# A change to a kernel

A Trainium2 kernel in raw Bass. Each change is traced through the code before it is run; then its result is given, and at the end why.

## The inputs

From the reference program:

~~~python
D_MODEL = 1024
BATCH = 1
SEQ = 1024
DEPTH = 1
DEC_BATCH = 1
DEC_SEQ = 64
PAST_LEN = 512
CHUNK = 64
Q_BLOCK = 128
D_LRU = 1024
N_LRU_HEADS = 8
LRU_HEAD = D_LRU // N_LRU_HEADS
CONV_W = 4
LRU_C = 8.0
N_HEADS = 8
N_KV_HEADS = 2
HEAD_DIM = 128
GROUP = N_HEADS // N_KV_HEADS
D_ATT = N_HEADS * HEAD_DIM
KV_DIM = N_KV_HEADS * HEAD_DIM
N_IDX_HEADS = 8
IDX_DIM = 64
TOPK_MAX = 256
D_MIX = D_LRU + D_ATT
IN_SPLITS = (D_LRU, D_LRU, D_ATT, KV_DIM, KV_DIM, D_ATT, N_IDX_HEADS * IDX_DIM, IDX_DIM, N_IDX_HEADS)
IN_OFFSETS = (1024, 2048, 3072, 3328, 3584, 4608, 5120, 5184)
D_IN = 5192
EPS = 1e-6
kernel_name = "hybrid_rglru_dsa_stream_step"
_drawn_inputs = setup_inputs
def setup_inputs(seed: int = 0) -> dict:
    key = jax.random.key(seed)
    ks = jax.random.split(key, 24)
    f32 = jnp.float32
    nrm = lambda k, s, sc: jax.random.normal(k, s, f32) * sc
    u = jax.random.uniform(ks[20], (DEPTH, D_LRU), f32, 0.9, 0.999)
    p = u ** (1.0 / LRU_C)
    lru_lambda = jnp.log(p) - jnp.log1p(-p)
    return {
        "x_prompt": nrm(ks[0], (BATCH, SEQ, D_MODEL), 1.0),
        "x_sample": nrm(ks[1], (DEC_BATCH, DEC_SEQ, D_MODEL), 1.0),
        "c_prompt": nrm(ks[2], (BATCH, D_MODEL), 1.0),
        "c_sample": nrm(ks[3], (DEC_BATCH, D_MODEL), 1.0),
        "cache_k": nrm(ks[4], (DEPTH, DEC_BATCH, PAST_LEN, N_KV_HEADS, HEAD_DIM), 1.0),
        "cache_v": nrm(ks[5], (DEPTH, DEC_BATCH, PAST_LEN, N_KV_HEADS, HEAD_DIM), 1.0),
        "cache_idx_k": nrm(ks[6], (DEPTH, DEC_BATCH, PAST_LEN, IDX_DIM), 1.0),
        "state_lru_h": nrm(ks[7], (DEPTH, DEC_BATCH, D_LRU), 0.5),
        "state_conv": nrm(ks[8], (DEPTH, DEC_BATCH, CONV_W - 1, D_LRU), 1.0),
        "w_mod": nrm(ks[9], (DEPTH, D_MODEL, 3 * D_MODEL), 0.5 * D_MODEL ** -0.5),
        "b_mod": nrm(ks[10], (DEPTH, 3 * D_MODEL), 0.02),
        "g_norm": 1.0 + nrm(ks[11], (DEPTH, D_MODEL), 0.02),
        "w_in": nrm(ks[12], (DEPTH, D_MODEL, D_IN), D_MODEL ** -0.5),
        "conv_w": nrm(ks[13], (DEPTH, CONV_W, D_LRU), CONV_W ** -0.5),
        "conv_b": nrm(ks[14], (DEPTH, D_LRU), 0.02),
        "w_r": nrm(ks[15], (DEPTH, N_LRU_HEADS, LRU_HEAD, LRU_HEAD), LRU_HEAD ** -0.5),
        "b_r": nrm(ks[16], (DEPTH, N_LRU_HEADS, LRU_HEAD), 0.02),
        "w_i": nrm(ks[17], (DEPTH, N_LRU_HEADS, LRU_HEAD, LRU_HEAD), LRU_HEAD ** -0.5),
        "b_i": nrm(ks[18], (DEPTH, N_LRU_HEADS, LRU_HEAD), 0.02),
        "lru_lambda": lru_lambda,
        "g_a": 1.0 + nrm(ks[19], (DEPTH, D_LRU), 0.02),
        "g_b": 1.0 + nrm(ks[21], (DEPTH, D_ATT), 0.02),
        "w_out": nrm(ks[22], (DEPTH, D_MIX, D_MODEL), D_MIX ** -0.5),
        "g_final": 1.0 + nrm(ks[23], (D_MODEL,), 0.02),
    }
def setup_inputs(seed=0):
    import zlib
    import numpy as np
    out = dict(_drawn_inputs(seed))
    spreads = {}
    factors = {'g_norm': 2.771, 'b_r': 8.0, 'b_i': 7.042, 'g_a': 8.0, 'g_b': 8.0, 'g_final': 2.902}
    for name, (base, spread) in spreads.items():
        noise = np.random.default_rng([zlib.crc32(name.encode()), seed]).standard_normal(out[name].shape)
        drawn = base * np.exp(spread * noise) if base else spread * noise
        out[name] = __import__('jax').numpy.asarray(drawn.astype(out[name].dtype))
    for name, factor in factors.items():
        out[name] = (out[name] * factor).astype(out[name].dtype)
    return out
~~~

## The kernel

This version passes the check below. Parts that the changes do not touch are left out, as marked.

~~~python
import concourse.bass as bass
import concourse.mybir as mybir
import numpy as np
from concourse.alu_op_type import AluOpType as ALU
# ... lines 5 to 10 stand in the diff
KT = D // P
T_PROMPT = 1024
T_SAMPLE = 64
S0 = T_PROMPT + 4
TP = S0 + T_SAMPLE
NCH = 3
CH = TP // NCH
CHUNK = 64
PAST = 512
NKEY = T_PROMPT + PAST + T_SAMPLE
NH, NKV, GROUP = 8, 2, 4
IDX = 64
# ... lines 23 to 29 stand in the diff
NT = 9
ROUND_ONE_TILES = (7, 6, 5, 4, 3, 2)
XA, ZA, QQ, KK, VV, ZB, IQ, IK = 0, 1024, 2048, 3072, 3328, 3584, 4608, 5120
V_SHIFT, V_SCALE, V_GATE, V_GN, V_CW, V_CB, V_LAM, V_BR, V_BI, V_GA, V_GB, V_H0, V_SC, V_DECAY, NVEC = (
    0, 8, 16, 24, 32, 64, 72, 80, 88, 96, 104, 112, 120, 144, 160)
J_IQ, J_Q, J_K, J_V, J_LRU, J_ZB, J_END = 1, 5, 13, 15, 17, 33, 41
S_LRU, S_ZB = 17, 49
SETS_PER_STEP = 4
def tile_at(i):
    return (i * P, P) if i < NT - 1 else (S0, T_SAMPLE)
def keys_of(i):
    return (0, P * (i + 1)) if i < NT - 1 else (T_PROMPT, PAST + T_SAMPLE)
def pieces_of(i):
    n = keys_of(i)[1]
# ... lines 44 to 46 left out
def score_at(i):
    if i == NT - 1:
        return sum(P * (t + 1) for t in range(2, 8))
    return sum(P * (t + 1) for t in range(2, i))
def bias_at(i):
    return sum(P * (t + 1) for t in range(min(i, NT - 1)))
SCORES = score_at(NT - 1) + PAST + T_SAMPLE
BIASES = bias_at(NT - 1) + PAST + T_SAMPLE
INDEX_TILES = (7, 6, 5, 4, 3, 2, 8)
POOL_TILES = (3, 8)
def index_units():
    parts = [[(i, h, p) for i in INDEX_TILES if (i in POOL_TILES) == pool for h in range(NH)
              for p in range(len(pieces_of(i)))] for pool in (False, True)]
    spread = [((n + 0.5) / len(part), unit) for part in parts for n, unit in enumerate(part)]
    return [unit for _, unit in sorted(spread)]
INDEX_UNITS = index_units()
def units_before(u):
    pool = INDEX_UNITS[u][0] in POOL_TILES
    return sum((i in POOL_TILES) == pool for i, _, _ in INDEX_UNITS[:u])
POOL_UNITS = sum(i in POOL_TILES for i, _, _ in INDEX_UNITS)
DVE_UNITS = len(INDEX_UNITS) - POOL_UNITS
# ... lines 68 to 72 left out
SMALL_PASS = PASSES.index((1, 0))
def key_tiles(i):
    k0, n = keys_of(i)
    return [(k0 + P * t, min(P, n - P * t)) for t in range((n + P - 1) // P)]
OUT_ORDER = [(0, 0), (1, 0), (2, 0), (3, 0), (0, 1), (1, 1)]
# ... lines 78 to 84 left out
def attention_order():
    steps = [("head", u) for u in range(GROUP)] + [("turn", 0)]
    x = fills = 0
    def fill(n):
        nonlocal fills
        for _ in range(min(n, INSIDE * KT - fills)):
# ... lines 91 to 95 left out
    for a, (i, g) in enumerate(PASSES):
# ... lines 97 to 124 left out
TURNS = [(a, t) for a, (i, g) in enumerate(PASSES) for t in range(len(key_tiles(i)))]
TURN_BANK_USERS = [step for step in attention_order() if step[0] in ("turn", "row")]
def turn_bank(kind, n):
    return 4 + TURN_BANK_USERS.index((kind, n)) % 2
def turn_bank_user_before(kind, n):
    r = TURN_BANK_USERS.index((kind, n))
    return TURN_BANK_USERS[r - 2] if r >= 2 else None
MOD_CHUNKS = 8
MOD_CH = 2 * D // MOD_CHUNKS
DVE_CHUNKS = (3, 4)
PE_CHUNKS = tuple(m for m in range(MOD_CHUNKS) if m not in DVE_CHUNKS)
DVE_COLS = slice(MOD_CH * DVE_CHUNKS[0], MOD_CH * (DVE_CHUNKS[-1] + 1))
# ... lines 137 to 153 stand in the diff
    base = (nc.sbuf_base + 31) // 32 * 32
    def at(name, shape, dt, off):
        return nc.alloc_sbuf_tensor_at(name, shape, dt, offset=off)
    def nbytes(shape, dt):
        n = 2 if dt == BF16 else 4
        for s in shape[1:]:
            n *= s
        return (n + 31) // 32 * 32
    class Zone:
        def __init__(self, start):
            self.start = self.end = start
        def take(self, name, shape, dt):
            t = at(name, shape, dt, self.end)
            self.end += nbytes(shape, dt)
            assert self.end <= nc.sbuf_usable_end, (name, self.end)
            return t
    keep = Zone(base)
    ident = keep.take("ident", [P, P], F32)
    ones = keep.take("ones", [P, P], F32)
    vec = keep.take("vec", [P, NVEC], F32)
    mod = keep.take("mod", [P, 16, 2], F32)
    shiftscale = keep.take("shiftscale", [P, KT, 2], F32)
    gate_cols = keep.take("gate_cols", [P, KT, 2], F32)
    silc = keep.take("silc", [P, KT, 2], F32)
    craw = keep.take("craw", [P, 2, KT], F32)
    conv_cols = keep.take("conv_cols", [P, NVEC // 8], F32)
    gate_cols_now = keep.take("gate_cols_now", [P, NVEC // 8], F32)
    soft = keep.take("soft", [P, 4, KT], F32)
    ssq = keep.take("ssq", [P, 3, NT], F32)
    norm_v = keep.take("norm_v", [P, NT], F32)
    norm_q = keep.take("norm_q", [P, NT], F32)
    norm_t = keep.take("norm_t", [P, NT], F32)
# ... lines 186 to 193 stand in the diff
    zone_scores = keep.end
    scores = keep.take("scores", [P, SCORES], F32)
    zone_h = keep.end
    zh = Zone(zone_h)
    h_hi = zh.take("h_hi", [P, KT, TP], F32R)
    h_lo = zh.take("h_lo", [P, KT, TP], F32R)
    z = Zone(zone_scores)
    x_diags = z.take("x_diags", [P, NT, P], F32)
    mod_rows = z.take("mod_rows", [P, 2 * D], F32)
    mod_acc = z.take("mod_acc", [P, 2, MOD_CH * len(DVE_CHUNKS)], F32)
    w_mod_raw = at("w_mod_raw", [P, KT, 2 * D], F32, zone_h)
    zone_w = zh.end
    zw = Zone(zone_w)
    w_raw = zw.take("w_raw", [P, 2, KT, P], F32)
    zone_wsplit = zw.end
    w_hi = zw.take("w_hi", [P, 2, KT, P], F32R)
    w_lo = zw.take("w_lo", [P, 2, KT, P], F32R)
    zone_s = zw.end
    zs = Zone(zone_s)
    stage = zs.take("stage", [P, 2, TP], F32)
    zone_x = zs.end
    z = Zone(zone_x)
    x_in = z.take("x_in", [P, NT, D], F32)
    x_t = z.take("x_t", [P, KT, TP], F32)
    vrows = z.take("vrows", [P, 2, P], F32)
    z = Zone(zone_x)
    iq_parts = z.take("iq_parts", [P, NH, TP], F32R)
# ... lines 221 to 227 left out
    padded = z.take("padded", [P, TP + 4], F32)
    conv = z.take("conv", [P, TP], F32)
    conv_hi = z.take("conv_hi", [P, TP], F32R)
    conv_lo = z.take("conv_lo", [P, TP], F32R)
    gate_r = z.take("gate_r", [P, TP], F32)
    gate_i = z.take("gate_i", [P, TP], F32)
    decay_t = z.take("decay_t", [P, TP], F32)
    tanh_t = z.take("tanh_t", [P, TP], F32)
    mult = z.take("mult", [P, TP], F32)
    hidden = z.take("hidden", [P, TP], F32)
    silu_z = z.take("silu_z", [P, TP], F32)
    y_a = z.take("y_a", [P, TP], F32)
# ... lines 240 to 247 stand in the diff
    v_hi = zx.take("v_hi", [P, 13, NKV * P], F32R)
    v_lo = zx.take("v_lo", [P, 13, NKV * P], F32R)
    zone_kv = zx.end
    z = Zone(zone_kv)
    k_raw = z.take("k_raw", [P, NKV, NKEY], F32)
    v_raw = at("v_raw", [P, 13, NKV * P], F32, zone_kv)
    z = Zone(max(z.end, zone_kv + nbytes([P, 13, 256], F32)))
# ... lines 255 to 261 left out
    zone_bias = z.end
    bias = z.take("bias", [P, BIASES], BF16)
# ... lines 264 to 268 left out
    probs_a = z.take("probs_a", [P, 4, D], F32)
    o_norm = z.take("o_norm", [P, 512], F32)
    probs_c = at("probs_c", [P, 8, 2 * P], F32, zone_scores)
    probs_b = at("probs_b", [P, 4, D], F32, zone_wsplit)
    z = Zone(zone_h)
    woa_hi = z.take("woa_hi", [P, KT, D], F32R)
    woa_lo = z.take("woa_lo", [P, KT, D], F32R)
    zone_pt = z.end
    pt_hi = z.take("pt_hi", [P, 2, 512], F32R)
    wo_raw = at("wo_raw", [P, 2, D], F32, zone_w)
    z = Zone(zone_x)
    wob_hi = z.take("wob_hi", [P, KT, D], F32R)
    wob_raw = at("wob_raw", [P, KT, D], F32, z.end)
    wob_lo = z.take("wob_lo", [P, KT, D], F32R)
    gf_rows = z.take("gf_rows", [P, D], F32)
    z = Zone(zone_bias + nbytes([P, bias_at(2)], BF16))
    acc = [z.take("acc0", [P, D], F32), z.take("acc1", [P, D], F32), at("acc2", [P, D], F32, zone_pt)]
    x_res = at("x_res", [P, 2, D], F32, zone_w)
    y_fin = at("y_fin", [P, 2, D], F32, zone_s)
# ... lines 288 to 291 left out
    gate_rows = z.take("gate_rows", [P, 2, D], F32)
    y_raw = z.take("y_raw", [P, 2, KT, P], F32)
    ps = nc.alloc_psum_tensor("ps", [P, 8, 512], F32)
    q_s = nc.dram_tensor("q_scratch", [NH, P, TP], F32, kind="Internal").ap()
    k_s = nc.dram_tensor("k_scratch", [NKV, P, TP], F32, kind="Internal").ap()
    zb_s = nc.dram_tensor("zb_scratch", [NH, P, TP], F32, kind="Internal").ap()
    y_s = nc.dram_tensor("y_scratch", [2, KT, P, TP], F32, kind="Internal").ap()
# ... lines 299 to 301 left out
    def f32(ap):
        return ap.bitcast(F32)
# ... lines 304 to 350 left out
    index_added = sem("index_added")
    pool_added = sem("pool_added")
    masked = sem("masked")
    select = sem("select")
# ... lines 355 to 357 left out
    kv_out = [sem(f"kv_out{i}") for i in range(2)]
# ... lines 359 to 375 left out
    ya_out = sem("ya_out")
# ... lines 377 to 394 left out
    bias_done = sem("bias_done")
# ... lines 396 to 440 left out
    with block:
        @block.sync
        def _(sp):
            def load_w(j, col, width=P):
# ... lines 445 to 448 left out
                sp.dma_start(w_raw[:, slot, :, 0:width], w_in[:, :, bass.ds(col, width)]).then_inc(w_landed[slot], 16)
# ... lines 450 to 454 left out
            def load_mod(m):
                cols = slice(MOD_CH * m, MOD_CH * (m + 1))
                sp.dma_start(w_mod_raw[:, :, cols], w_mod[:, :, cols]).then_inc(wmod_in[m], 16)
# ... lines 458 to 488 left out
            sp.dma_start(a["ik_sample"].rearrange("l b t d -> (l b t) d"),
                         ikw_rows[0:T_SAMPLE, 8, 0:IDX]).then_inc(ik_out, 16)
            load_w(J_Q, QQ)
            load_w(J_Q + 1, QQ + P)
            def store_q(j, head, slot):
                sp.wait_ge(set_read, 3 * j + 3)
                sp.dma_start(q_s[bass.ds(head, 1)].rearrange("h p t -> (h p) t"), stage[:, slot, :]).then_inc(staged[slot], 16)
# ... lines 496 to 504 left out
            for m in range(4):
# ... lines 506 to 512 left out
                if m >= 1:
                    sp.wait_ge(kv_read, 3 * m)
                    sp.dma_start(kv_dst[m - 1][0], kv_rows[:, (m - 1) % 2, 0:8, :]).then_inc(kv_out[(m - 1) % 2], 16)
                    sp.dma_start(kv_dst[m - 1][1], kv_rows[0:T_SAMPLE, (m - 1) % 2, 8, :]).then_inc(kv_out[(m - 1) % 2], 16)
            def load_gates(i):
                sp.dma_start(gw_raw[:, 0, :], a["w_r"][0, bass.ds(i, 1)].rearrange("h i j -> (h i) j")).then_inc(gw_in, 16)
                sp.dma_start(gw_raw[:, 1, :], a["w_i"][0, bass.ds(i, 1)].rearrange("h i j -> (h i) j")).then_inc(gw_in, 16)
            sp.wait_ge(index_added, DVE_UNITS)
# ... lines 521 to 524 left out
            sp.dma_start(kv_dst[3][0], kv_rows[:, 1, 0:8, :]).then_inc(kv_out[1], 16)
            sp.dma_start(kv_dst[3][1], kv_rows[0:T_SAMPLE, 1, 8, :]).then_inc(kv_out[1], 16)
            def load_gate_block(i):
                if not isinstance(i, int) or i > 0:
                    sp.wait_ge(gate_ready, i)
                sp.dma_start(wg_raw[:, :, :], w_mod[:, :, bass.ds(i * P + 2 * D, P)]).then_inc(wg_in, 16)
            def store_ya(i):
                sp.wait_ge(lru, i * 7 + 8)
                sp.dma_start(y_s[0, bass.ds(i, 1)].rearrange("h p t -> (h p) t"), y_a[:, :]).then_inc(ya_out, 16)
# ... lines 534 to 536 left out
            def lru_step(i, col_xa, col_za):
                load_w(i * 2 + (J_LRU + 4), col_xa)
                load_w(i * 2 + (J_LRU + 5), col_za)
                sp.wait_ge(gw_lo_done, i + 1)
                load_gates(i + 1)
                load_gate_block(i + 1)
                store_ya(i)
# ... lines 544 to 552 left out
            def load_keys():
                sp.wait_ge(v_lo_done, 2)
                for g in range(NKV):
                    sp.dma_start(k_raw[:, g, 0:T_PROMPT], k_s[g, :, 0:T_PROMPT]).then_inc(k_in, 16)
                    sp.dma_start(k_raw[:, g, T_PROMPT + PAST:], k_s[g, :, S0:]).then_inc(k_in, 16)
            def load_values():
                sp.wait_ge(ya_out, 129)
# ... lines 560 to 562 left out
                sp.wait_ge(kv_out[0], 64)
                sp.wait_ge(kv_out[1], 64)
# ... lines 565 to 619 left out
            def load_y(e):
                t, half = OUT_ORDER[e]
# ... lines 622 to 624 left out
                sp.dma_start(y_raw[:, e % 2, :, 0:rows_], y_s[half, :, :, t0:t0 + rows_].rearrange("k p t -> p k t")).then_inc(y_in[e % 2], 16)
# ... lines 626 to 671 left out
            sp.dma_start(gf_rows[:, :], a["g_final"].rearrange("(b d) -> b d", b=1).broadcast_to([P, D])).then_inc(gf_in, 16)
# ... lines 673 to 686 left out
            sp.wait_ge(kv_out[0], 64)
            sp.wait_ge(kv_out[1], 64)
# ... lines 689 to 692 left out
        def _(pool):
# ... lines 694 to 697 left out
            pool.memset(ones[:, :], 1.0).then_inc(const_done, 1)
            pool.memset(x_t[:, :, T_PROMPT:S0], 0.0).then_inc(const_done, 1)
# ... lines 700 to 712 left out
            for u, (i, h, p_) in enumerate(INDEX_UNITS):
# ... lines 714 to 726 left out
                else:
                    pool.tensor_tensor(r, r, weights, ALU.mult).then_inc(pool_added, 1)
                    pool.wait_ge(pool_added, 2 * v + 1)
                    pool.tensor_tensor(out, out, r, ALU.add).then_inc(pool_added, 1)
# ... lines 731 to 745 left out
            def square_hidden(i):
# ... lines 747 to 749 left out
                pool.tensor_tensor(hsq[:, :], hsq[:, :], mult[:, :], ALU.add).then_inc(hsq_step, 1)
# ... lines 751 to 763 left out
            def scale_zb(m):
                slot = (J_ZB + m) % 2
                pool.wait_ge(set_read, 3 * (S_ZB + m) + 3 if m else 3 * (S_ZB - 2) + 3)
                pool.tensor_tensor(stage[:, slot, :], stage[:, slot, :],
                                   vec[:, V_GB + m:V_GB + m + 1].broadcast_to([P, TP]), ALU.mult).then_inc(zb_scaled, 1)
# ... lines 769 to 779 left out
            for m in range(1, KT):
# ... lines 781 to 783 left out
                if m == 3:
# ... lines 785 to 787 left out
                    pool.tensor_tensor(v_lo[0:T_SAMPLE, 12, :], v_raw[0:T_SAMPLE, 12, :],
                                       f32(v_hi[0:T_SAMPLE, 12, :]), ALU.subtract).then_inc(v_lo_done, 1)
# ... lines 790 to 801 left out
            for kind, n in attention_order():
# ... lines 803 to 813 left out
                elif kind == "out":
                    t0, r = tile_at(PASSES[n][0])
                    pool.wait_ge(o_sq_done, n + 1)
                    pool.tensor_tensor(o_sq[:, 0:2 * r], o_sq[:, 0:2 * r], o_sq[:, 2 * r:4 * r], ALU.add).then_inc(osum, 1)
                    pool.wait_ge(osum, 3 * n + 2)
                    pool.tensor_tensor(o_sq[:, 0:r], o_sq[:, 0:r], o_sq[:, r:2 * r], ALU.add).then_inc(osum, 1)
                    pool.wait_ge(osum, 3 * n + 3)
                    pool.tensor_tensor(hsq[:, t0:t0 + r], hsq[:, t0:t0 + r], o_sq[:, 0:r], ALU.add).then_inc(osum, 1)
# ... lines 822 to 824 left out
        def _(act):
# ... lines 826 to 828 left out
            def square_x(i):
# ... lines 830 to 833 left out
                nc.scalar.activation(stage[0:n, i % 2, 0:D], x_in[0:n, i, :], ACT.Square,
                                     accum_out=ssq[0:n, 0, i:i + 1]).then_inc(sq_done, 1)
            def root(n, rows_=P, cols=slice(0, NT)):
                act.wait_ge(rs_step, 6 * n + 1)
                nc.scalar.activation(norm_q[0:rows_, cols], norm_v[0:rows_, cols], ACT.Sqrt).then_inc(rs_sqrt, 1)
# ... lines 839 to 854 left out
            nc.scalar.activation(soft[:, 0, :], vec[:, V_LAM:V_LAM + 8], ACT.Abs).then_inc(soft_act, 1)
            act.wait_ge(soft_act, 1)
            nc.scalar.activation(soft[:, 0, :], soft[:, 0, :], ACT.Exp, scale=-1.0).then_inc(soft_act, 1)
# ... lines 858 to 888 left out
            nc.scalar.activation(ikw_rows[0:T_SAMPLE, 8, :], ps[0:T_SAMPLE, 7, 216:288], ACT.Copy).then_inc(ik_read, 1)
# ... lines 890 to 897 left out
            for u, (i, h, p_) in enumerate(INDEX_UNITS):
# ... lines 899 to 906 left out
                else:
                    dst = relu[0:rows_, v % 3, 0:n]
                    if v >= 3:
                        act.wait_ge(index_added, v - 2)
# ... lines 911 to 927 left out
            def read_rows(m):
                slot = m % 2
                if m == 0:
                    act.wait_ge(ik_out, 32)
                    act.wait_ge(index_added, DVE_UNITS)
                    act.wait_ge(pool_added, 2 * POOL_UNITS)
                if m >= 2:
                    act.wait_ge(kv_out[slot], 32)
# ... lines 936 to 942 left out
                nc.scalar.activation(kv_rows[0:T_SAMPLE, slot, 8, :], ps[0:T_SAMPLE, 6, 0:P], ACT.Copy).then_inc(kv_read, 1)
# ... lines 944 to 986 left out
            def lru_step(i, last):
                s0 = i * SETS_PER_STEP + (S_LRU + 1)
                read_set.parity = (S_LRU + 1) % 2
                split_w((J_LRU + 1) % 2, i + ((J_LRU + 3) // 2 + 1), s0 * 3 + 3)
                take_cols(gate_cols_now, i).then_inc(gate_cols_done, 1)
                act.wait_ge(lru, i * 7 + 1)
                read_set(s0, silu_z[:, :], ACT.Silu)
                if last:
                    read_zb(0, s0 + 1)
                else:
                    read_xa(i + 1, s0 + 1)
                act.wait_ge(gate_cols_done, i + 1)
                read_set(s0 + 2, gate_r[:, :], ACT.Sigmoid, bias=gcol(V_BR))
                read_set(s0 + 3, gate_i[:, :], ACT.Sigmoid, bias=gcol(V_BI))
                split_w(J_LRU % 2, i + ((J_LRU + 4) // 2 + 1), s0 * 3 + 6)
                act.wait_ge(set_read, s0 * 3 + 9)
                nc.scalar.activation(tanh_t[:, :], gate_r[:, :], ACT.Tanh, scale=gcol(V_DECAY))
                nc.scalar.activation(decay_t[:, :], gate_r[:, :], ACT.Exp, scale=gcol(V_DECAY + 8)).then_inc(decays, 1)
                act.wait_ge(decays, i * 2 + 1)
                act.wait_ge(hsq_step, i * 2 + 1)
                nc.scalar.activation(mult[:, :], decay_t[:, :], ACT.Square).then_inc(decays, 1)
                if not last:
                    first_tap(i + 1)
                act.wait_ge(mult_sq, i + 1)
                nc.scalar.activation(mult[:, :], mult[:, :], ACT.Sqrt).then_inc(mult_done, 1)
                if not last:
                    round_conv(i + 1)
# ... lines 1014 to 1032 left out
            def exponentials(n):
# ... lines 1034 to 1037 left out
                nc.scalar.activation(w, w, ACT.Exp, bias=small[0:rows_, 0, n % 8:n % 8 + 1], scale=-1.0,
                                     accum_out=small[0:rows_, 2, n % 8:n % 8 + 1]).then_inc(exp_done, 1)
# ... lines 1040 to 1047 left out
            for m in range(1, KT - 1):
# ... lines 1049 to 1051 left out
                if m == 3:
                    act.wait_ge(v_in, 48)
                    nc.scalar.activation(v_hi[:, 0:12, :], v_raw[:, 0:12, :], ACT.Copy).then_inc(v_hi_done, 1)
                    nc.scalar.activation(v_hi[0:T_SAMPLE, 12, :], v_raw[0:T_SAMPLE, 12, :], ACT.Copy).then_inc(v_hi_done, 1)
                if m == 4:
                    act.wait_ge(ssa_ready, 1)
                    nc.scalar.activation(ssq[:, 1, 0:8], ps[:, 6, 0:16:2], ACT.Copy).then_inc(ssa_read, 1)
                    nc.scalar.activation(ssq[0:T_SAMPLE, 1, 8:9], ps[0:T_SAMPLE, 6, 16:17], ACT.Copy).then_inc(ssa_read, 1)
                    act.wait_ge(lasts_ready, 1)
                    nc.scalar.activation(lasts_t[:, :], ps[0:64, 7, 0:P], ACT.Copy).then_inc(lasts_read, 1)
                if m == 5:
                    act.wait_ge(k_in, 64)
                    for g in range(NKV):
                        act.wait_ge(ck_t, g + 1)
                        nc.scalar.activation(k_raw[:, g, T_PROMPT:T_PROMPT + PAST], ps[:, 6 + g, :], ACT.Copy).then_inc(ck_read, 1)
# ... lines 1067 to 1159 left out
            for t in range(NT):
                rows_ = tile_at(t)[1]
                act.wait_ge(out_step, 3 * t + 3)
                nc.scalar.activation(acc[t % 3][0:rows_, :], y_fin[0:rows_, t % 2, :], ACT.Square,
                                     accum_out=ssq[0:rows_, 0, t:t + 1]).then_inc(fin_sq, 1)
# ... lines 1165 to 1170 left out
        def _(pe):
# ... lines 1172 to 1210 left out
            for m in dve_blocks:
                for b in range(2):
                    cols = slice(P * m - DVE_COLS.start, P * (m + 1) - DVE_COLS.start)
# ... lines 1214 to 1219 left out
            def project(j, s, slot, width=P, first=False):
                pe.wait_ge(w_lo_done, j + 1)
                for c in range(NCH):
# ... lines 1223 to 1225 left out
                    for k in range(KT):
                        cols = slice(CH * c, CH * (c + 1))
# ... lines 1228 to 1234 left out
            for k in range(KT):
                if k in POOL_LOW:
                    pe.wait_ge(h_lo_pool, POOL_LOW.index(k) + 1)
                else:
                    pe.wait_ge(h_lo_done, k + 1 - sum(q < k for q in POOL_LOW))
                for j in range(2):
                    width = (72, P)[j]
                    for c in range(NCH):
                        cols = slice(CH * c, CH * (c + 1))
# ... lines 1244 to 1267 left out
            for u, (i, h, p_) in enumerate(INDEX_UNITS):
# ... lines 1269 to 1278 left out
                if q_step_after(u):
                    b, c, k = q_step_after(u)
                    j, cols = J_Q + b, slice(CH * c, CH * (c + 1))
# ... lines 1282 to 1292 left out
            def turn_rows(m):
                slot = (J_K + m) % 2
                pe.wait_ge(set_read, 3 * (J_K + m) + 3)
                for part, tiles in enumerate((range(0, 4), range(4, 8), (8,))):
                    bank = (6, 7, 6)[part]
                    if part < 2:
                        if m >= 1:
                            pe.wait_ge(kv_read, 3 * m)
                        else:
                            pe.wait_ge(relu_done, len(INDEX_UNITS))
# ... lines 1303 to 1316 left out
            def lru_step(i):
                s0 = i * SETS_PER_STEP + (S_LRU + 1)
                project.parity = (S_LRU + 1) % 2
                project(i * 2 + (J_LRU + 1), s0, (J_LRU + 1) % 2)
                project(i * 2 + (J_LRU + 2), s0 + 1, J_LRU % 2)
                pe.wait_ge(conv_lo_done, i + 1)
                pe.wait_ge(gw_lo_done, i + 1)
                for q in range(2):
                    for c in range(NCH):
                        pe.wait_ge(set_read, s0 * 3 + (3 * q + c + 1))
                        cols = slice(CH * c, CH * (c + 1))
                        split3(0, gw_hi[:, q, :], gw_lo[:, q, :], conv_hi[:, cols], conv_lo[:, cols],
                               ps[:, 3 * project.parity + c, 0:CH], True, True).then_inc(set_ready, 1)
                    project.parity = 1 - project.parity
                pe.wait_ge(wg_in, i * 16 + 16)
                for k in range(KT):
                    x = nc.tensor.matmul(ps[:, 7, bass.ds(i * 2, 2)], wg_raw[:, k, :], silc[:, k, :],
                                         start=(k == 0), stop=(k == KT - 1))
                x.then_inc(gate_ready, 1)
# ... lines 1336 to 1349 left out
            nc.tensor.transpose(ps[0:64, 7, 0:P], lasts[:, :, :].rearrange("p v b -> p (v b)"), ident[:, :]).then_inc(lasts_ready, 1)
# ... lines 1351 to 1358 left out
            def out_step_of(e, k):
                t, half = OUT_ORDER[e]
# ... lines 1361 to 1363 left out
                for q in range(2):
                    cols = slice(512 * q, 512 * (q + 1))
# ... lines 1366 to 1378 left out
            def logits_of(n):
# ... lines 1380 to 1388 left out
                for q in range((keys + 511) // 512):
                    off, w = 512 * q, min(512, keys - 512 * q)
                    cols = slice(k0 + off, k0 + off + w)
# ... lines 1392 to 1395 left out
            for c in range(NCH):
                pe.wait_ge(set_read, 3 * (S_ZB + 7) + c + 1 - 6)
                cols = slice(CH * c, CH * (c + 1))
# ... lines 1399 to 1410 left out
            for kind, n in attention_order():
# ... lines 1412 to 1435 left out
                elif kind == "mix":
# ... lines 1437 to 1446 left out
                    kt, cols = key // P, slice(P * g, P * (g + 1))
# ... lines 1448 to 1488 left out
            for e in range(4, 2 * NT):
# ... lines 1490 to 1492 left out
                else:
                    t, half = OUT_ORDER[e - 4]
# ... lines 1495 to 1500 left out
        def _(dve):
# ... lines 1502 to 1504 left out
            V.tensor_copy(vec[:, 0:V_DECAY], ps[:, 5, 0:V_DECAY]).then_inc(vec_done, 1)
            dve.wait_ge(vec_done, 1)
            def inv_rms(n, src, dst, rows_=P, cols=slice(0, NT)):
                v, q, t = norm_v[0:rows_, cols], norm_q[0:rows_, cols], norm_t[0:rows_, cols]
                src, dst = src[0:rows_, cols], dst[0:rows_, cols]
                V.tensor_scalar(v, src, 1.0 / D, EPS, ALU.mult, ALU.add).then_inc(rs_step, 1)
# ... lines 1511 to 1517 left out
                V.tensor_scalar(t, t, -0.5, 1.5, ALU.mult, ALU.add).then_inc(rs_step, 1)
# ... lines 1519 to 1535 left out
            inv_rms(1, ssq[:, 0, :], rstd[:, 0, :], P, slice(len(EARLY_TILES), NT))
# ... lines 1537 to 1541 left out
            def soft_next(ins):
                steps[0] += 1
                ins.then_inc(soft_step, 1)
                dve.wait_ge(soft_step, steps[0])
            e_, s_, q_, p_ = (soft[:, n, :] for n in range(4))
            soft_next(V.tensor_scalar(s_, e_, 2.0, None, ALU.add))
# ... lines 1548 to 1551 left out
            for d in (13, 11, 9, 7, 5, 3):
                soft_next(V.scalar_tensor_tensor(p_, p_, 1.0 / d, q_, ALU.add, ALU.mult))
            soft_next(V.scalar_tensor_tensor(p_, p_, 1.0, s_, ALU.add, ALU.mult))
            soft_next(V.tensor_scalar(q_, vec[:, V_LAM:V_LAM + 8], -1.0, 0.0, ALU.mult, ALU.max))
            soft_next(V.scalar_tensor_tensor(p_, p_, 2.0, q_, ALU.mult, ALU.add))
            soft_next(V.tensor_scalar(vec[:, V_DECAY:V_DECAY + 8], p_, 8.0, None, ALU.mult))
            soft_next(V.tensor_scalar(vec[:, V_DECAY + 8:V_DECAY + 16], p_, -8.0, None, ALU.mult))
            for m in DVE_CHUNKS:
                dve.wait_ge(wmod_in[m], 16)
            for k in range(KT):
                for b in range(2):
                    if k == 0:
                        x = V.tensor_scalar(mod_acc[:, b, :], w_mod_raw[:, k, DVE_COLS], silc[:, k, b:b + 1], None, ALU.mult)
                    else:
                        dve.wait_ge(mod_acc_step, 2 * k + b - 1)
                        x = V.scalar_tensor_tensor(mod_acc[:, b, :], w_mod_raw[:, k, DVE_COLS], silc[:, k, b:b + 1],
                                                   mod_acc[:, b, :], ALU.mult, ALU.add)
# ... lines 1569 to 1572 left out
            V.tensor_tensor(mod[:, :, :], ps[:, 0, 0:32].rearrange("p (m b) -> p m b", b=2),
                            vec[:, 0:16].unsqueeze(2).broadcast_to([P, 16, 2]), ALU.add).then_inc(mod_step, 1)
            dve.wait_ge(mod_step, 1)
            V.scalar_tensor_tensor(shiftscale[:, :, :], mod[:, 8:16, :], 1.0,
                                   vec[:, V_GN:V_GN + 8].unsqueeze(2).broadcast_to([P, 8, 2]),
                                   ALU.add, ALU.mult).then_inc(mod_step, 1)
# ... lines 1579 to 1584 left out
            for k in range(KT):
                for b, cols in ((0, slice(0, S0)), (1, slice(S0, TP))):
                    V.tensor_scalar(x_t[:, k, cols], x_t[:, k, cols], shiftscale[:, k, b:b + 1], mod[:, k, b:b + 1],
                                    ALU.mult, ALU.add).then_inc(h_full, 1)
# ... lines 1589 to 1594 left out
            for src, k0, n in ((stage[0:IDX, 0, 0:T_PROMPT], 0, T_PROMPT), (ps[0:IDX, 6, :], T_PROMPT, PAST),
                               (stage[0:IDX, 0, S0:TP], T_PROMPT + PAST, T_SAMPLE)):
                cols = slice(k0, k0 + n)
                V.tensor_copy(ik_hi[0:IDX, cols], src).then_inc(ik_parts, 1)
                V.tensor_copy(ik_hi[IDX:P, cols], src).then_inc(ik_parts, 1)
                dve.wait_ge(ik_parts, n_ik + 1)
                V.tensor_tensor(ik_lo[0:IDX, cols], src, f32(ik_hi[0:IDX, cols]), ALU.subtract).then_inc(ik_parts, 1)
                V.tensor_tensor(ik_lo[IDX:P, cols], src, f32(ik_hi[0:IDX, cols]), ALU.subtract).then_inc(ik_parts, 1)
# ... lines 1603 to 1605 left out
            V.tensor_scalar(iw[0:T_SAMPLE, 8, :], ikw_rows[0:T_SAMPLE, 8, IDX:72], IW_SCALE, None, ALU.mult).then_inc(iw_done, 1)
            lower, upper = slice(0, IDX), slice(IDX, P)
# ... lines 1608 to 1611 left out
                V.tensor_copy(iq_parts[lower, 2 * m, :], src[lower]).then_inc(iq_done, 1)
                V.tensor_copy(iq_parts[upper, 2 * m + 1, :], src[upper]).then_inc(iq_done, 1)
                dve.wait_ge(iq_done, 4 * m + 2)
                V.tensor_tensor(iq_parts[upper, 2 * m, :], src[lower], f32(iq_parts[lower, 2 * m, :]),
                                ALU.subtract).then_inc(iq_done, 1)
                V.tensor_tensor(iq_parts[lower, 2 * m + 1, :], src[upper], f32(iq_parts[upper, 2 * m + 1, :]),
                                ALU.subtract).then_inc(iq_done, 1)
# ... lines 1619 to 1625 stand in the diff
                off, n = pieces_of(i)[p_]
                out = scores[0:rows_, score_at(i) + off:score_at(i) + off + n]
                if i in POOL_TILES:
                    continue
                v = units_before(u)
                dve.wait_ge(relu_done, u + 1)
                if h == 0:
                    x = V.tensor_scalar(out, relu[0:rows_, v % 3, 0:n], iw[0:rows_, i, h:h + 1], None, ALU.mult)
                else:
                    dve.wait_ge(index_added, v - len(pieces_of(i)) + 1)
# ... lines 1636 to 1693 stand in the diff
                    other_taps(i + 1)
                dve.wait_ge(mult_done, i + 1)
                V.memset(mult[:, 0:1], 1.0).then_inc(lru, 1)
                V.memset(decay_t[:, S0 - 1:S0], 0.0).then_inc(lru, 1)
                dve.wait_ge(gated_u, i + 1)
                dve.wait_ge(lru, i * 7 + 3)
                V.tensor_tensor(mult[:, :], mult[:, :], gate_i[:, :], ALU.mult).then_inc(lru, 1)
                dve.wait_ge(lru, i * 7 + 4)
                V.tensor_copy(mult[:, S0 - 1:S0], col(V_H0, i)).then_inc(lru, 1)
                dve.wait_ge(lru, i * 7 + 5)
# ... lines 1704 to 1765 stand in the diff
                return probs_a[:, u % 8, :] if u % 8 < 4 else probs_b[:, u % 8 - 4, :]
            def invert(p_):
                r = tile_at(PASSES[p_][0])[1]
                c = slice(GROUP * p_ % 8, GROUP * p_ % 8 + GROUP)
                dve.wait_ge(exp_done, GROUP * (p_ + 1))
                if p_ >= 2:
                    dve.wait_ge(row_turned, p_ - 1)
                V.reciprocal(small[0:r, 3, c], small[0:r, 2, c]).then_inc(inv_done, 1)
            def scale_first(t):
                e = OUT_ORDER.index((t, 0))
                r = slice(0, tile_at(t)[1])
# ... lines 1777 to 1783 left out
            for kind, n in attention_order():
                if kind == "head":
                    p_ = n // GROUP
                    i, g = PASSES[p_]
                    rows_, keys = tile_at(i)[1], keys_of(i)[1]
# ... lines 1789 to 1794 left out
                    V.tensor_tensor_reduce(probs_of(n)[0:rows_, 0:keys], src, bias[0:rows_, bias_at(i):bias_at(i) + keys],
                                           -SM_SCALE, -NEG, ALU.add, ALU.min, small[0:rows_, 0, c:c + 1]).then_inc(logits, 1)
# ... lines 1797 to 1839 left out
            V.tensor_copy(ssq[0:T_SAMPLE, 2, 8:9], ps[0:T_SAMPLE, 6, 16:17]).then_inc(ssb_read, 1)
# ... lines 1841 to 1846 left out
            for t in range(NT):
                rows_ = tile_at(t)[1]
                r = slice(0, rows_)
                e = OUT_ORDER.index((t, 1))
# ... lines 1851 to 1853 left out
                V.scalar_tensor_tensor(w, banks(e, r), rstd[r, 2, t:t + 1], w, ALU.mult, ALU.add).then_inc(out_step, 1)
# ... lines 1855 to 1860 left out
                V.tensor_tensor(y, w, x_res[r, t % 2, :], ALU.add).then_inc(out_step, 1)
# ... lines 1862 to 1893 left out
~~~

## The check

Each version is built for the chip and then run in the instruction-level simulator with its race detector on. The run must end, and the outputs must be finite and agree with the reference within bounds. A version can fail by a data race, a semaphore race, a deadlock, NaN or inf, wrong values, a read of memory that it has not written, or a refusal by the build. The simulator fills memory that was never written with NaN and refuses most reads of bytes that still belong to an earlier tile. The race detector takes semaphore waits and drains, with what follows from them, as order. Queue order serves between TensorE's matmuls and transposes, except in the row-tile case below; on another engine it does not order a compute instruction's write after an earlier compute instruction's read, whatever the distance. It also counts as data races, when nothing orders them, two engines on one PSUM bank and 32-partition quadrant, reads included; two matmuls from different row tiles of one tiling mode into one bank and quadrant; and two Pool instructions in which different Q7 cores both read or both write the same 16 partitions, the cores being counted from each operand's start partition. A wait on an engine's compute instruction covers its earlier compute instructions. Most reads of SBUF or PSUM bytes last written under another tensor's name are refused, padding included.

## Change 1, to the kernel above

~~~diff
--- before.py
+++ after.py
@@ -5,6 +5,7 @@
 F32 = mybir.dt.float32
 F32R = mybir.dt.float32r
 BF16 = mybir.dt.bfloat16
+U32 = mybir.dt.uint32
 ACT = mybir.ActivationFunctionType
 P = 128
 D = 1024
@@ -23,7 +24,6 @@
 TOPK_P, TOPK_S = 256, 144
 EPS = 1e-6
 NEG = -3.4028234663852886e38
-TAKEN = -3.0e38
 BIAS = -1.0e30
 SM_SCALE = P ** -0.5
 IW_SCALE = (NH * IDX) ** -0.5
@@ -137,17 +137,13 @@
 EARLY_TILES = (0, 1, 2, 3)
 LATE_TILES = (4, 5, 6, 7, 8)
 POOL_LOW = (2, 5)
-SHARED_ROUNDS = TOPK_S // 8
-Q_ROUNDS = 12
-TOPK_ROUNDS = TOPK_P // 8
-LAST_ROUNDS = 3
-FIRST_TILES = (7, 6)
-FIRST_ROUNDS = (7, 7, 7, 6, 6, 6)
-FIRST_SELECTION = 1 + max(units_before(u) for u, (i, _, _) in enumerate(INDEX_UNITS) if i in FIRST_TILES)
-BEFORE_LRU = (ROUND_ONE_TILES, (5, 4, 3, 2))
-EARLY = (5, 4, 3, 2)
-LATE = ((7, 6), (7, 6, 3, 2))
-PER_STEP = 2 * (len(EARLY) + sum(len(tiles) for tiles in LATE))
+TOP_BIT = 30
+BITS_BEFORE_LRU = 21
+WIDE, NARROW = (7, 6), (5, 4, 3, 2, 8)
+PICK_TILES = WIDE + NARROW
+WIDE_COLS, NARROW_COLS = slice(0, len(WIDE)), slice(len(WIDE), len(PICK_TILES))
+def wanted(i):
+    return TOPK_P if i < NT - 1 else TOPK_S
 def build(nc, a):
     def sem(name):
         return nc.alloc_semaphore(name)
@@ -186,8 +182,8 @@
     rstd = keep.take("rstd", [P, 3, NT], F32)
     iw = keep.take("iw", [P, NT, NH], F32)
     small = keep.take("small", [P, 4, 8], F32)
-    best = keep.take("best", [P, 7, 8], F32)
-    held = soft[:, 0, 0:1]
+    pick = keep.take("pick", [P, 5, 8], F32)
+    thr = keep.take("thr", [P, 2, 8], U32)
     lasts = keep.take("lasts", [P, 8, 8], F32)
     lasts_t = keep.take("lasts_t", [64, P], F32)
     hsq = keep.take("hsq", [P, TP], F32)
@@ -240,8 +236,11 @@
     gw_raw = z.take("gw_raw", [P, 2, P], F32)
     gw_hi = z.take("gw_hi", [P, 2, P], F32R)
     gw_lo = z.take("gw_lo", [P, 2, P], F32R)
+    kv_rows_at = z.end
     kv_rows = z.take("kv_rows", [P, 2, NT, P], F32)
     wg_raw = z.take("wg_raw", [P, KT, P], F32)
+    tie_eq = at("tie_eq", [P, D], BF16, kv_rows_at)
+    tie_rank = at("tie_rank", [P, D], F32, kv_rows_at + nbytes([P, D], BF16))
     zx = Zone(zone_x)
     k_hi = zx.take("k_hi", [P, NKV, NKEY], F32R)
     k_lo = zx.take("k_lo", [P, NKV, NKEY], F32R)
@@ -1619,7 +1618,8 @@
             def mask(i):
                 end = score_at(i) + P * (i + 1)
                 V.memset(scores[0:CHUNK, end - CHUNK:end], NEG).then_inc(masked, 1)
-            V.memset(soft[:, 3, 0:1], 0.0).then_inc(select, 1)
+            V.memset(pick[:, :, :], 0.0).then_inc(select, 1)
+            V.memset(f32(thr[:, :, :]), 2.0).then_inc(select, 1)
             dve.wait_ge(iw_done, 2)
             for u, (i, h, p_) in enumerate(INDEX_UNITS):
                 rows_ = tile_at(i)[1]
@@ -1636,58 +1636,121 @@
                     x = V.scalar_tensor_tensor(out, relu[0:rows_, v % 3, 0:n], iw[0:rows_, i, h:h + 1], out,
                                                ALU.mult, ALU.add)
                 x.then_inc(index_added, 1)
-                v += 1 - FIRST_SELECTION
-                if v == 0:
-                    dve.wait_ge(index_added, FIRST_SELECTION)
-                    for tile in FIRST_TILES:
-                        mask(tile)
-                    dve.wait_ge(masked, len(FIRST_TILES))
-                if v > 0 and v % 3 == 0 and v // 3 <= 2 * len(FIRST_ROUNDS):
-                    step = v // 3 - 1
-                    tile = FIRST_ROUNDS[step // 2]
-                    w = scores[:, score_at(tile):score_at(tile) + keys_of(tile)[1]]
-                    b = best[:, tile - 2, :]
-                    dve.wait_ge(select, step + 1)
-                    if step % 2 == 0:
-                        V.max(b, w).then_inc(select, 1)
-                    else:
-                        V.match_replace(w, b, w, TAKEN).then_inc(select, 1)
             dve.wait_ge(index_added, DVE_UNITS)
             dve.wait_ge(pool_added, 2 * POOL_UNITS)
             for i in ROUND_ONE_TILES:
-                if i not in FIRST_TILES:
-                    mask(i)
+                mask(i)
             dve.wait_ge(masked, len(ROUND_ONE_TILES))
-            def select_round(tiles, before):
-                w = {i: (scores[0:tile_at(i)[1], score_at(i):score_at(i) + keys_of(i)[1]],
-                         best[0:tile_at(i)[1], min(i, 8) - 2, :]) for i in tiles}
-                dve.wait_ge(select, before)
-                V.memset(held, 0.0)
-                for i in tiles:
-                    V.max(w[i][1], w[i][0]).then_inc(select, 1)
-                dve.wait_ge(select, before + len(tiles))
-                V.memset(held, 0.0)
-                for i in tiles:
-                    V.match_replace(w[i][0], w[i][1], w[i][0], TAKEN).then_inc(select, 1)
-            n_select = 1 + 2 * len(FIRST_ROUNDS)
-            with dve.Fori(0, Q_ROUNDS) as i:
-                select_round(INDEX_TILES, i * 14 + n_select)
-            n_select += 14 * Q_ROUNDS
+            count, sign, sign2, short, top = (pick[:, n, :] for n in range(5))
+            cut, flip = thr[:, 0, :], thr[:, 1, :]
+            chosen = [2]
+            counted = {}
+            def choose(ins):
+                chosen[0] += 1
+                ins.then_inc(select, 1)
+                return chosen[0]
+            def tile_scores(i):
+                return scores[0:tile_at(i)[1], score_at(i):score_at(i) + keys_of(i)[1]]
+            def cell(t, i):
+                j = PICK_TILES.index(i)
+                return t[0:tile_at(i)[1], j:j + 1]
+            def tally(i, limit, start, op=ALU.is_ge):
+                r, n = tile_at(i)[1], keys_of(i)[1]
+                counted[i] = choose(V.tensor_scalar(bias[0:r, 0:n], tile_scores(i), limit, start, op, ALU.add,
+                                                    accum_out=cell(count, i)))
+            for i in PICK_TILES:
+                tally(i, 0.0, -float(wanted(i)))
+            dve.wait_ge(select, chosen[0])
+            cols = slice(0, len(PICK_TILES))
+            choose(V.tensor_scalar(sign2[:, cols], count[:, cols], 0.0, 2.0, ALU.is_ge, ALU.mult))
+            dve.wait_ge(select, chosen[0])
+            choose(V.tensor_scalar(sign[:, cols], sign2[:, cols], -1.0, None, ALU.add))
+            dve.wait_ge(select, chosen[0])
+            for i in PICK_TILES:
+                n = keys_of(i)[1]
+                choose(V.tensor_scalar(cell(short, i), cell(sign, i), 0.5 * (n + 1) - wanted(i), -0.5 * (n + 1),
+                                       ALU.mult, ALU.add))
+            for i in PICK_TILES:
+                choose(V.tensor_scalar(tile_scores(i), tile_scores(i), cell(sign, i), None, ALU.mult))
+            dve.wait_ge(select, chosen[0])
+            def settle(bit, cols, part):
+                if part == 0:
+                    choose(V.tensor_scalar(flip[:, cols], count[:, cols], 0.0, float(1 << bit), ALU.is_lt, ALU.mult))
+                else:
+                    choose(V.scalar_tensor_tensor(cut[:, cols], flip[:, cols], (1 << bit) >> 1, cut[:, cols],
+                                                  ALU.bitwise_xor, ALU.bitwise_xor))
+            settled = {"wide": 0, "narrow": 0}
+            def bit_step(bit):
+                limit = lambda i: f32(cell(cut, i))
+                dve.wait_ge(select, settled["wide"])
+                tally(7, limit(7), cell(short, 7))
+                if bit < TOP_BIT:
+                    dve.wait_ge(select, counted[8])
+                    settle(bit + 1, NARROW_COLS, 0)
+                    half = chosen[0]
+                tally(6, limit(6), cell(short, 6))
+                if bit < TOP_BIT:
+                    dve.wait_ge(select, half)
+                    settle(bit + 1, NARROW_COLS, 1)
+                    settled["narrow"] = chosen[0]
+                dve.wait_ge(select, settled["narrow"])
+                tally(5, limit(5), cell(short, 5))
+                dve.wait_ge(select, counted[6])
+                settle(bit, WIDE_COLS, 0)
+                half = chosen[0]
+                tally(4, limit(4), cell(short, 4))
+                dve.wait_ge(select, half)
+                settle(bit, WIDE_COLS, 1)
+                settled["wide"] = chosen[0]
+                for i in (3, 2, 8):
+                    tally(i, limit(i), cell(short, i))
+            def last_bits():
+                dve.wait_ge(select, counted[8])
+                settle(0, NARROW_COLS, 0)
+                dve.wait_ge(select, chosen[0])
+                settle(0, NARROW_COLS, 1)
+                dve.wait_ge(select, chosen[0])
+                choose(V.tensor_tensor(top[:, cols], f32(cut[:, cols]), sign[:, cols], ALU.mult))
+                dve.wait_ge(kv_out[0], 64)
+                dve.wait_ge(kv_out[1], 64)
+            def rank_ties(i):
+                r, n = tile_at(i)[1], keys_of(i)[1]
+                x, t = tile_scores(i), cell(top, i)
+                out = bias[0:r, bias_at(i):bias_at(i) + n]
+                eq, rank = tie_eq[0:r, 0:n], tie_rank[0:r, 0:n]
+                choose(V.tensor_scalar(x, x, cell(sign, i), None, ALU.mult))
+                dve.wait_ge(select, chosen[0])
+                choose(V.tensor_scalar(out, x, t, -float(wanted(i)), ALU.is_gt, ALU.add, accum_out=cell(count, i)))
+                choose(V.tensor_scalar(eq, x, t, None, ALU.is_equal))
+                dve.wait_ge(select, chosen[0])
+                choose(V.tensor_tensor_scan(rank, ones[0:r, 0:1].broadcast_to([r, n]), eq, cell(count, i),
+                                            ALU.mult, ALU.add))
+                dve.wait_ge(select, chosen[0])
+                choose(V.scalar_tensor_tensor(eq, rank, 0.0, eq, ALU.is_le, ALU.mult))
+                dve.wait_ge(select, chosen[0])
+                choose(V.tensor_tensor(out, out, eq, ALU.add))
+                dve.wait_ge(select, chosen[0])
+                V.tensor_scalar(out, out, 0.0, BIAS, ALU.is_equal, ALU.mult).then_inc(bias_done, 1)
+            slots = [lambda b=b: bit_step(b) for b in range(TOP_BIT, -1, -1)]
+            slots += [last_bits] + [lambda i=i: rank_ties(i) for i in PICK_TILES]
+            for _ in range(BITS_BEFORE_LRU):
+                slots.pop(0)()
             V.memset(padded[:, 0:3], 0.0).then_inc(taps, 1)
             V.memset(soft[:, 1, 0:1], 0.0).then_inc(lru, 1)
             V.memset(soft[:, 2, 0:1], 0.0).then_inc(ya_out, 1)
             def col(v, i):
-                return vec[:, bass.ds(i + v, 1)]
+                return vec[:, i + v:i + v + 1]
             def other_taps(i):
                 dve.wait_ge(tap0, i + 1)
-                V.tensor_copy(lasts[:, 0:3, bass.ds(i, 1)], padded[:, T_PROMPT:T_PROMPT + 3].unsqueeze(2))
-                V.tensor_copy(lasts[:, 3:6, bass.ds(i, 1)], padded[:, TP:TP + 3].unsqueeze(2))
+                V.tensor_copy(lasts[:, 0:3, i:i + 1], padded[:, T_PROMPT:T_PROMPT + 3].unsqueeze(2))
+                V.tensor_copy(lasts[:, 3:6, i:i + 1], padded[:, TP:TP + 3].unsqueeze(2))
                 for j in range(1, 4):
                     V.scalar_tensor_tensor(conv[:, :], padded[:, j:j + TP], col(V_CW + 8 * j, i), conv[:, :],
                                            ALU.mult, ALU.add).then_inc(taps, 1)
                     dve.wait_ge(taps, i * 3 + (j + 1))
             def lru_step(i, last):
-                select_round(EARLY, i * PER_STEP + n_select)
+                if slots:
+                    slots.pop(0)()
                 dve.wait_ge(decays, i * 2 + 2)
                 V.scalar_tensor_tensor(mult[:, :], mult[:, :], 1.0, tanh_t[:, :], ALU.add, ALU.mult).then_inc(mult_sq, 1)
                 if not last:
@@ -1704,62 +1767,32 @@
                 dve.wait_ge(hsq_step, i * 2 + 1)
                 V.tensor_tensor_scan(hidden[:, :], decay_t[:, :], mult[:, :], 0.0, ALU.mult, ALU.add).then_inc(lru, 1)
                 dve.wait_ge(lru, i * 7 + 6)
-                V.tensor_copy(lasts[:, 6:8, bass.ds(i, 1)],
+                V.tensor_copy(lasts[:, 6:8, i:i + 1],
                               hidden[:, T_PROMPT - 1:TP:TP - T_PROMPT].unsqueeze(2)).then_inc(lru, 1)
                 dve.wait_ge(ya_out, i * 16 + 1)
                 V.scalar_tensor_tensor(y_a[:, :], hidden[:, :], col(V_GA, i), silu_z[:, :], ALU.mult, ALU.mult).then_inc(lru, 1)
-                done = 2 * len(EARLY)
-                for tiles in LATE:
-                    select_round(tiles, i * PER_STEP + (n_select + done))
-                    done += 2 * len(tiles)
+                for _ in range(1 + (len(slots) > 2 * (7 - i))):
+                    if slots:
+                        slots.pop(0)()
             other_taps(0)
-            for tiles in BEFORE_LRU:
-                select_round(tiles, n_select)
-                n_select += 2 * len(tiles)
-            with dve.Fori(0, 7) as i:
-                lru_step(i, False)
-            lru_step(7, True)
-            n_select += PER_STEP * KT
+            for i in range(8):
+                lru_step(i, i == 7)
             dve.wait_ge(gate_ready, KT)
             V.tensor_tensor(gate_cols[:, :, :], ps[:, 7, 0:16].rearrange("p (m b) -> p m b", b=2),
                             vec[:, V_GATE:V_GATE + 8].unsqueeze(2).broadcast_to([P, 8, 2]), ALU.add).then_inc(gate_read, 1)
-            with dve.Fori(0, SHARED_ROUNDS - Q_ROUNDS) as i:
-                select_round((8,), i * 2 + n_select)
-            n_select += 2 * (SHARED_ROUNDS - Q_ROUNDS)
-            left = {i: TOPK_ROUNDS - Q_ROUNDS - FIRST_ROUNDS.count(i) - sum(i in tiles for tiles in BEFORE_LRU)
-                    - KT * sum(i in tiles for tiles in (EARLY, *LATE)) for i in ROUND_ONE_TILES}
-            def rounds_left(keep):
-                n = n_select
-                while max(left.values()) > keep:
-                    tiles = tuple(i for i in ROUND_ONE_TILES if left[i])
-                    rounds = min(min(left[i] for i in tiles), max(left.values()) - keep)
-                    with dve.Fori(0, rounds) as i:
-                        select_round(tiles, i * (2 * len(tiles)) + n)
-                    n += 2 * len(tiles) * rounds
-                    for i in tiles:
-                        left[i] -= rounds
-                return n
-            n_select = rounds_left(LAST_ROUNDS)
+            while slots:
+                slots.pop(0)()
             dve.wait_ge(k_hi_done, 1)
             V.tensor_tensor(k_lo[:, 1, :], k_raw[:, 1, :], f32(k_hi[:, 1, :]), ALU.subtract).then_inc(k_lo_dve, 1)
-            n_select = rounds_left(0)
             dve.wait_ge(ssa_read, 2)
             inv_rms(2, ssq[:, 1, :], rstd[:, 1, :])
-            dve.wait_ge(kv_out[0], 64)
-            dve.wait_ge(kv_out[1], 64)
-            dve.wait_ge(ya_out, 129)
-            dve.wait_ge(select, n_select)
             n0 = bias_at(2)
             V.memset(bias[:, 0:n0], 0.0).then_inc(bias_done, 1)
-            dve.wait_ge(bias_done, 1)
+            dve.wait_ge(bias_done, len(PICK_TILES) + 1)
             for i in (0, 1):
                 end = bias_at(i) + P * (i + 1)
                 V.memset(bias[0:CHUNK, end - CHUNK:end], BIAS).then_inc(bias_done, 1)
-            V.tensor_scalar(bias[:, n0:bias_at(8)], scores[:, 0:score_at(8)], TAKEN, BIAS,
-                            ALU.not_equal, ALU.mult).then_inc(bias_done, 1)
-            V.tensor_scalar(bias[0:T_SAMPLE, bias_at(8):], scores[0:T_SAMPLE, score_at(8):], TAKEN, BIAS,
-                            ALU.not_equal, ALU.mult).then_inc(bias_done, 1)
-            dve.wait_ge(bias_done, 5)
+            dve.wait_ge(bias_done, len(PICK_TILES) + 3)
             def probs_of(u):
                 if u >= GROUP * SMALL_PASS:
                     return probs_c[:, u % 8, :]
~~~

### Trace

**Step 1, the hunks in order.**
- Header: `U32` added, `TAKEN` dropped. The round constants give way to `TOP_BIT = 30`, `BITS_BEFORE_LRU = 21`, `PICK_TILES = (7,6,5,4,3,2,8)` and `wanted`.
- `best` and `held` become `pick` [P,5,8] F32 and `thr` [P,2,8] U32.
- `tie_eq` and `tie_rank` are laid over `kv_rows`.
- Two memsets now seed `select`.
- Selection during indexing is removed, and all masks come after it.
- max/match_replace becomes a bitwise threshold search: `tally`, `settle`, `bit_step`, `last_bits`, `rank_ties`.
- DVE's LRU loop is unrolled, with slots mixed in.
- The tail loses the `ya_out` 129 wait, and `bias_done` is counted anew.

**Step 2, space.** `best` took 7·8·4 = 224 bytes. `pick` takes 160 and `thr` 64, which is 224. `keep` does not grow. `tie_eq` (2048) plus `tie_rank` (4096) is 6144, inside the 9216 of `kv_rows`. `wg_raw` keeps its place.

**Step 3, are the seeds ready?** `V.memset(f32(thr...), 2.0)` leaves 0x40000000, bit 30, in `cut`. The first tally writes `count`, which was zeroed earlier. `dve.wait_ge(index_added, DVE_UNITS)` waits on later DVE work, so both memsets are covered. `choose` starts from 2 and matches the two increments. Column 8 on rows 64 to 127 holds the zeros from `pick`, so the full-height `settle` reads written bytes.

**Step 4, arithmetic.** For tile 7 the count starts at -256, and `sign` is +1 if at least 256 scores are nonnegative. Then `short` = 0.5·1025-256-0.5·1025 = -256. For sign -1 it is -(1025-256) = -769, and the 256th largest of x is the 769th largest of -x. This is right. Tile 8 gives -144 or -433.

A kept bit means count ≥ 0. Otherwise `flip` = 2^bit, and `cut ^ flip ^ (bit>>1)` clears it and sets the next. At bit 0 the constant is 0. Float 2^30 converts exactly to U32. By the Trainium skill's vector state page, raw-bit xor is exact and an immediate there is a raw pattern.

Negated masks are +3.4e38. There are 64 of them against a rank of at least 129 on tile 2 (384-256+1), so they do not become the threshold, and `cut` stays below the inf pattern.

The tally needs op1 to act as the accumulation with `start` as its seed, and `out` to stay 0/1 in `rank_ties`. The printed lines use it consistently in both places, but the Trainium skill does not say how scalar2 acts there.

**Step 5, order inside `bit_step`.** First trip, bit 30: the wait before it covers `short` and the sign multiply. Tallies 7, 6 and 5 run, then `wait counted[6]`, settle wide 0, tally 4, wait `half`, settle wide 1, then 3, 2, 8.

Bit 29: `settled["wide"]` is awaited, so `cut` is ready for tally 7, and the settle that read `count` for 7 and 6 has finished. `wait counted[8]` precedes the narrow settle, so the readers of narrow `cut` are done before it is rewritten. Tally 5 waits `settled["narrow"]`, so the reader of its old count is done. Bit 15 has the same shape. After bit 0, `last_bits` settles only the narrow part, the wide one being settled inside the step. Each read-then-write pair on `count`, `flip` and `cut` has a wait between.

**Step 6, do the tallies collide in their throwaway output?** All write `bias[0:r, 0:n]`, and tallies 3, 2 and 8 follow each other with no wait. Nothing reads those bytes. These are writes after writes on one engine. The check denies queue order to a write after an earlier read; for write after write it gives no explicit line. The ScalarE/VectorE queues are strict FIFO in the PSUM page, but the vector page says a start gap is no visibility fence. This remains a possible race, unresolved by the text.

**Step 7, who else owns the bias bytes that early?** From `zone_x`, k and v halves take 2·12800+2·13312 = 52224. `v_raw` ends at 65536, then lines 255 to 261, left out, precede `zone_bias`. If the LRU zone starts at `zone_x`, its twelve vectors take 12·4384 = 52608, gates 3072, `kv_rows` ends at 64896 and `wg_raw` at 68992. `load_values` waiting for both `ya_out` and `kv_out` fits this layout, since `v_raw` then covers `y_a` and `kv_rows`. Bias is then clear of `kv_rows` and `y_a`. Whether it clears `wg_raw` needs 3456 bytes in the unseen lines. The index buffers, apart from `ikw_rows` with its stores, are finished by the `index_added` and `pool_added` waits.

**Step 8, slots.** 31 + 1 + 7 = 39, less 21 leaves 18. Steps 0, 1, 2 take three each (18, 15, 12, 9), step 3 takes two (7), then 5, 3, 1, and step 7 takes the last at its start. `last_bits` is the eleventh, at the end of step 3. Its `kv_out` waits for 64 are met by stores that SP issues before its LRU work; no cycle shows.

**Step 9, tie buffers against `v_raw`.** `load_values` waits `ya_out` 129. That needs the store of step 7, which waits the `lru` increment of `y_a`, later on DVE than every `rank_ties`. Ordered. The store reads of `kv_rows` end at `kv_out` 64, before `tie_eq` is first written.

**Step 10, `rank_ties`.** x regains its sign; `top` is covered by the next `select` wait. `out` is gt and `count` is gt minus wanted. The scan starts there and adds ties, so rank ≤ 0 keeps exactly the missing ones. `eq` and `rank` are written before they are read, each under its own name, and reuse by the next tile follows waits. `ones` was written by Pool before its index adds, so `pool_added` covers it. All operands start at partition 0.

**Step 11, removed waits.** Within an LRU step, `lru` i·7+3 covers the previous step's hidden and `y_a`. The scan's read of `mult` is covered by i·7+6, so `select_round` was not needed there. The lost 129 wait still follows through `k_hi_done`, whose keys load after `v_lo_done`. `bias_done` reaches 7, the memset makes 8, two chunks 10; waits are 8 and 10. Columns 0 to 383 do not meet `rank_ties` output, which begins at 384.

**Step 12, weighing.** No certain fault appears. The riskiest new access is the early junk write into `bias`; the index waits close it against indexing, while `wg_raw` rests on unseen space and the repeated writes on the detector's treatment of write after write. The forecast is a pass, with a data race as the main alternative.

Verdict before the run: it passes the check (chance of passing: 66 in 100).

### Result

The version failed with a data race.

~~~text
RaceCondition: Single-core race (core 0)
WRITE(bias_124) without proper synchronization with prior op WRITE(bias_124) which is DVE instruction #196, but this WRITE is only synchronized with DVE instructions through #195.
Prior Instruction I-7706 : DVE TensorScalarPtr wait:S[masked]>=6 out=[dt.bfloat16@bias_124_set:[[5184, 128], [1, 1024]], dt.float32@pick_67_set:[[40, 128], [1, 1]]] in=[dt.float32@scores_72_set+3200:[[4800, 128], [1, 1024]], 0, -256] op0=AluOpType.is_ge reverse0=False op1=AluOpType.add reverse1=False apply_transpose=False is_tensor_scalar_addr=False is_scalar_tensor_tensor=False is_tensor_tensor_scan=False negate_second_output=False  update:S[select]++1
Current Instruction I-7707 : DVE TensorScalarPtr out=[dt.bfloat16@bias_124_set:[[5184, 128], [1, 896]], dt.float32@pick_67_set+1:[[40, 128], [1, 1]]] in=[dt.float32@scores_72_set+2304:[[4800, 128], [1, 896]], 0, -256] op0=AluOpType.is_ge reverse0=False op1=AluOpType.add reverse1=False apply_transpose=False is_tensor_scalar_addr=False is_scalar_tensor_tensor=False is_tensor_tensor_scan=False negate_second_output=False  update:S[select]++1
~~~

## Trying a fix

Step 6 found this: prior I-7706 is the opening tally of tile 7 (1024 columns), current I-7707 that of tile 6 (896), both writing bias from column 0. Waiting for the previous tally inside `tally` orders every such pair, 3, 2 and 8 included, without early writes to more bias bytes.

~~~diff
--- before.py
+++ after.py
@@ -1657,4 +1657,6 @@
             def tally(i, limit, start, op=ALU.is_ge):
                 r, n = tile_at(i)[1], keys_of(i)[1]
+                if counted:
+                    dve.wait_ge(select, max(counted.values()))
                 counted[i] = choose(V.tensor_scalar(bias[0:r, 0:n], tile_scores(i), limit, start, op, ALU.add,
                                                     accum_out=cell(count, i)))
~~~

The largest value in `counted` belongs to the latest tally, so each junk write now follows the one before it. No count or byte moves, and each wait names an earlier DVE increment, so none can deadlock. Open risks are a wg_raw overlap in unseen lines and rows 64 to 127 of the tile 8 column, where a zero count keeps every bit and `top` reads a NaN pattern that nothing later uses. Chance of passing: 66 in 100.

The patched version produced NaN or inf.

~~~text
NonfiniteError: thr_68 has 64 nan elements, 7.142857142857142%
~~~

### A second try, on top of the first

The data race no longer shows; the second fault named in the forecast does. `top` reads `f32(cut[:, cols])`, 128 rows by 7 columns, which is 896 elements, and 64 of 896 is the printed 7.14%. Tile 8 tallies only rows 0 to 63, so in rows 64 to 127 its `count` keeps the 0.0 that the change's memset of `pick` gave it. In `settle`, 0.0 `is_lt` 0.0 gives flip 0, so each bit is kept and the next one set, from 0x40000000 up to 0x7fffffff, a NaN. A repair can make those rows reject every bit. A start of -1.0 gives flip = 2^bit each time, and `cut` ends at 0. The live cells of `count` and `short` are written before they are read, and `sign` and `sign2` in full, so the one memset serves.

~~~diff
--- before.py
+++ after.py
@@ -1619,5 +1619,5 @@
                 end = score_at(i) + P * (i + 1)
                 V.memset(scores[0:CHUNK, end - CHUNK:end], NEG).then_inc(masked, 1)
-            V.memset(pick[:, :, :], 0.0).then_inc(select, 1)
+            V.memset(pick[:, :, :], -1.0).then_inc(select, 1)
             V.memset(f32(thr[:, :, :]), 2.0).then_inc(select, 1)
             dve.wait_ge(iw_done, 2)
~~~

In the 64 idle rows `sign` becomes -1 and `top` a finite zero that no tile uses; live rows keep their values, and no wait, count or byte changes. The search up to `last_bits` has now run without a race report. Still untested are `rank_ties`, the waits removed from the later LRU steps, the overlays on kv_rows, and whether scalar2 seeds only the accumulator; wrong values or a late race are the main alternatives. Chance of passing: 77 in 100.

The patched version passed the check.

The pass confirms both hunks together. It also clears `rank_ties` and the overlays under this check; the patched version was not run on a chip. While all tallies write from column 0 of `bias`, each of them needs order after the one before. Separate bytes such as `bias[0:r, bias_at(i):bias_at(i) + n]` are another way. The `wg_raw` risk was a guess at left-out lines, and no run raised it. `sign` and `sign2` are not written "in full": `cols` leaves out column 7, which nothing reads.

## Why change 1 failed

The check's description decides the race: waits and drains count as order, and queue order serves between TensorE's matmuls and transposes, the row-tile case apart. On DVE a second write to the same bytes therefore needs a wait or a drain before it. Before the change, each `V.max` wrote its tile's own `best` row and each `match_replace` its own tile's scores, with `select` waits between rounds.

For the second fault the rule is that NaN in a value a Vector instruction reads as float fails the check, even in rows whose result is discarded. A full-height Vector operation that reads float values needs finite values on rows that a shorter tile leaves alone. This NaN stays in rows 64 to 127 of the tile 8 column, which `rank_ties` does not read, so the -1.0 start changes no selected key.

Only the checker objects to the race. These bytes are scratch: the counts go to separate `count` cells, and `rank_ties` and the later memsets rewrite `bias`, after waits, before its contents are used. Either order of the junk writes gives the same result.

The trace in hindsight. Step 6 held the race and left it open. It said of write after write that the check "gives no explicit line", though the rule on order covers the case. It named only "tallies 3, 2 and 8"; the opening loop over `PICK_TILES` comes first, and inside `bit_step` tiles 7 and 6, 5 and 4, and 4 and 3 overlap too, since the waits between them are for earlier `select` values. So do tile 8 and the next bit's tile 7, because `settled["wide"]` is set before tallies 3, 2 and 8, and, at bit 30 alone, tiles 6 and 5, where `settled["narrow"]` is still 0. Step 12 then turned an open race into a pass.

Step 3 is wrong on the index: tile 8 sits in column 6 of `pick`. It also stopped at "holds the zeros" and did not follow them through `settle`. Step 4's claim that `cut` stays below the inf pattern is false on rows 64 to 127 of that column. `rank_ties` does not use those rows, yet the run after the first try stopped there. The patched version's -1.0 start clears every bit in them.

To carry over. When a loop of Vector instructions is kept only for its accumulator output, check where each discarded elementwise result lands: under this checker, overlapping scratch writes need a wait or a drain between them, or separate bytes. Where a later operation runs at full height, follow the values of the unused rows as well.
